# A change to a kernel

A Trainium2 kernel in raw Bass. Each change is traced through the code before it is run; then its result is given, and at the end why.

## The inputs

From the reference program:

~~~python
D_MODEL = 1024
BATCH = 1
SEQ = 512
DEPTH = 1
SGU_WIDTH = D_MODEL
SGU_GROUPS = 8
SGU_GROUP_DIM = SGU_WIDTH // SGU_GROUPS
CHUNK = 128
HEAD_DIM = 64
N_Q_HEADS = D_MODEL // HEAD_DIM
N_KV_HEADS = N_Q_HEADS // 4
Q_PER_KV = N_Q_HEADS // N_KV_HEADS
WINDOW = 128
BLOCK = 128
ROPE_DIM = HEAD_DIM // 4
ROPE_THETA = 500000.0
ATTN_WIDTH = N_Q_HEADS * HEAD_DIM
KV_WIDTH = N_KV_HEADS * HEAD_DIM
D_FF = 4 * D_MODEL
EPS = 1e-6
IN_SPLITS = (SGU_WIDTH, SGU_WIDTH, ATTN_WIDTH, KV_WIDTH, KV_WIDTH, D_MODEL, D_MODEL)
IN_WIDTH = sum(IN_SPLITS)
kernel_name = "hybrid_gated_sgu_swa_sink_block"
_drawn_inputs = setup_inputs
def setup_inputs(seed: int = 0) -> dict:
    key = jax.random.key(seed)
    ks = jax.random.split(key, 20)
    f32 = jnp.float32
    def nrm(k, shape, scale):
        return jax.random.normal(k, shape, dtype=f32) * scale
    def gain(k, shape):
        return 1.0 + 0.05 * jax.random.normal(k, shape, dtype=f32)
    x = jax.random.normal(ks[0], (BATCH, SEQ, D_MODEL), dtype=f32)
    offset = jax.random.randint(ks[1], (BATCH, 1), 0, 4096, dtype=jnp.int32)
    positions = offset + jnp.arange(SEQ, dtype=jnp.int32)[None, :]
    return {
        "x": x,
        "positions": positions,
        "w_in": nrm(ks[2], (DEPTH, D_MODEL, IN_WIDTH), D_MODEL ** -0.5),
        "ln_v_gain": gain(ks[3], (DEPTH, SGU_WIDTH)),
        "ln_v_bias": nrm(ks[4], (DEPTH, SGU_WIDTH), 0.02),
        "w_spatial": nrm(ks[5], (DEPTH, SGU_GROUPS, CHUNK, CHUNK), CHUNK ** -0.5),
        "b_spatial": gain(ks[6], (DEPTH, SGU_GROUPS, CHUNK)),
        "sinks": nrm(ks[7], (DEPTH, N_Q_HEADS), 0.5),
        "w_a": nrm(ks[8], (DEPTH, SGU_WIDTH, D_MODEL), SGU_WIDTH ** -0.5),
        "w_b": nrm(ks[9], (DEPTH, ATTN_WIDTH, D_MODEL), ATTN_WIDTH ** -0.5),
        "w_o": nrm(ks[10], (DEPTH, D_MODEL, D_MODEL), D_MODEL ** -0.5),
        "norm_mix_pre": gain(ks[11], (DEPTH, D_MODEL)),
        "norm_mix_post": gain(ks[12], (DEPTH, D_MODEL)),
        "w_ff_in": nrm(ks[13], (DEPTH, D_MODEL, D_FF), D_MODEL ** -0.5),
        "w_ff_out": nrm(ks[14], (DEPTH, D_FF, D_MODEL), D_FF ** -0.5),
        "norm_ff_pre": gain(ks[15], (DEPTH, D_MODEL)),
        "norm_ff_post": gain(ks[16], (DEPTH, D_MODEL)),
    }
def setup_inputs(seed=0):
    import zlib
    import numpy as np
    out = dict(_drawn_inputs(seed))
    spreads = {}
    factors = {'ln_v_gain': 2.96, 'ln_v_bias': 7.304, 'sinks': 8.0}
    for name, (base, spread) in spreads.items():
        noise = np.random.default_rng([zlib.crc32(name.encode()), seed]).standard_normal(out[name].shape)
        drawn = base * np.exp(spread * noise) if base else spread * noise
        out[name] = __import__('jax').numpy.asarray(drawn.astype(out[name].dtype))
    for name, factor in factors.items():
        out[name] = (out[name] * factor).astype(out[name].dtype)
    return out
~~~

## The kernel

This version passes the check below. Parts that the changes do not touch are left out, as marked.

~~~python
from contextlib import ExitStack
import numpy as np
import concourse.bass as bass
from concourse import mybir
F32 = mybir.dt.float32
F32R = mybir.dt.float32r
I32 = mybir.dt.int32
ACT = mybir.ActivationFunctionType
ALU = mybir.AluOpType
P = 128
D = 1024
S = 512
TT = S // P
KT = D // P
HD = 64
NQ = D // HD
NKV = NQ // 4
QPK = NQ // NKV
NH = NQ + 2 * NKV
ROT = HD // 4 // 2
GROUPS = 8
FF = 4 * D
IN_W = 3 * D + 2 * NKV * HD + 2 * D
EPS = 1e-6
SCRATCH = 1024
ROOT_MEAN = D ** -0.5
NEG = -1e30
WARM_UP = 40
SLOTS = 4
UNIT = KT * P
COL = 512
C_U, C_V, C_Q = 0, D, 2 * D
C_KV = C_Q + D
C_GATES = C_KV + 2 * NKV * HD
U_QKV = 0
U_SIDE = U_QKV + 12
SIDE = 3 * KT
U_VSGU = U_SIDE + SIDE
U_WB = U_VSGU + 8
U_WA = U_WB + 8
U_WO = U_WA + 8
U_FF = U_WO + 8
CHUNKS = 4
FF_UNITS = FF // P // CHUNKS
PAIRS = FF_UNITS // 2
PRODUCTS = ["P1", "P5", "P6", "P7", "P4", "P3", "P2"]
ITEMS = FF_UNITS + 2 * len(PRODUCTS)
UNITS = U_FF + CHUNKS * ITEMS
LEFT = {"P1": 0, "P2": 1, "P4": 2, "P5": 3, "P6": 4, "P7": 5, "P3": 6}
ROTATING = ["P1", "P6", "P4", "P2"]
SUMS = ["T1a", "T1b", "T3a", "T2a", "T2b", "T3b", "T4a", "T4b"]
def item(c, n):
    return c * ITEMS + n
def product_item(c, name, h):
    return item(c, FF_UNITS + 2 * PRODUCTS.index(name) + h)
def up_slot(m):
    n = m % FF_UNITS
    return n if n < SLOTS else n % 2
def up_loads(m):
    return U_FF // SLOTS + sum(up_slot(x) == up_slot(m) for x in range(m + 1))
def ff_unit(m):
    return item(m // FF_UNITS, m % FF_UNITS)
def _pe_counts():
    unit_done, bank_done, n = {}, {}, 0
    def columns(first, units):
        nonlocal n
        for u in range(first, first + units):
            n += 1
            unit_done[u] = bank_done[u, 0] = n
    def rows(first, units, inside=SLOTS):
        nonlocal n
        last = first + units - 1
        for u in range(first, min(first + inside, last)):
            n += 1
            unit_done[u] = n
        if inside < units:
            for t in range(TT - 1):
                n += 1
                bank_done[last, t] = n
            for u in range(first + inside, last + 1):
                n += 1
                unit_done[u] = n
            bank_done[last, TT - 1] = n
        else:
            for t in range(TT):
                n += 1
                bank_done[last, t] = n
            unit_done[last] = n
    for b in range(3):
        rows(U_QKV + b * SLOTS, SLOTS)
    columns(U_SIDE, SIDE)
    for b in range(2):
        rows(U_VSGU + b * SLOTS, SLOTS)
    columns(U_WB, KT)
    columns(U_WA, KT)
    rows(U_WO, SLOTS)
    rows(U_WO + SLOTS, SLOTS, inside=0)
    for c in range(CHUNKS):
        columns(U_FF + item(c, 0), FF_UNITS)
        for name in PRODUCTS:
            u = U_FF + product_item(c, name, 0)
            if (c, name) != (CHUNKS - 1, PRODUCTS[-1]):
                n += 1
                unit_done[u] = n
            for p in range(2):
                n += 1
                bank_done[u + 1, p] = n
            unit_done[u + 1] = n
    return unit_done, bank_done
UNIT_DONE, BANK_DONE = _pe_counts()
BLOCK_COUNTS = SLOTS - 1 + TT
A_SIDE = 2 * TT
A_VSGU = A_SIDE + SIDE
A_WO = A_VSGU + 2 * TT
A_FF = A_WO + TT
V_KV = 0
V_WB = V_KV + TT
V_WA = V_WB + KT
V_WO = V_WA + KT
V_FF = V_WO + TT
Q_MIX = TT - 1
T_QK = TT
T_FF = T_QK + KT + NKV
SIDE_AHEAD = 4
STEPS = TT * NKV
SLOT_COUNT = STEPS + 2
SIDE_K_STEPS = (SIDE - SIDE_AHEAD) * KT
WO_ORDER = {
# ... lines 129 to 135 left out
def _before(kind, other):
    order = WO_ORDER["act"]
    return [sum(k == other for k, _ in order[:order.index((kind, t))]) for t in range(TT)]
SQX_BEFORE, SQ_BEFORE = _before("sq", "sqx"), _before("sqx", "sq")
def k_steps_until(slot):
    light, heavy, drain = 7, 10, 6
    if slot >= STEPS:
        return SIDE_K_STEPS - (SLOT_COUNT - 1 - slot) * drain
    return light * min(slot + 1, NKV) + heavy * max(slot + 1 - NKV, 0)
def side_finished(slot):
    before = k_steps_until(slot - 1) // KT if slot else 0
    return range(SIDE_AHEAD + before, SIDE_AHEAD + k_steps_until(slot) // KT)
def mix_groups_after(unit):
    return {3: [0, 1], 4: [2, 3], 5: [4, 5], 6: [6, 7]}.get(unit, [])
def _two_pi_parts():
    rest, parts = 2 * np.pi, []
    for low in (-9, -21, -33):
        part = np.floor(rest * 2.0 ** -low) * 2.0 ** low
        parts.append(float(part))
        rest -= part
    return parts + [float(np.float32(rest))]
TWO_PI = _two_pi_parts()
ROUND = 1.5 * 2.0 ** 23
PI32 = 3.1415925
INV_FREQ = [float(np.float32(500000.0 ** (-2 * i / (2 * ROT)))) for i in range(ROT)]
def hybrid_block(nc, x, positions, w_in, ln_v_gain, ln_v_bias, w_spatial, b_spatial, sinks, w_a, w_b,
# ... lines 162 to 165 left out
    def rows(w):
        return w[0].rearrange("(k p) n -> p k n", p=P)
    w_in_v, w_a_v, w_b_v, w_o_v = rows(w_in), rows(w_a), rows(w_b), rows(w_o)
    w_ff_in_v, w_ff_out_v = rows(w_ff_in), rows(w_ff_out)
    with ExitStack() as ctx:
        def sem(name):
            return ctx.enter_context(nc.semaphore(name))
        def keep(name, shape, dt=F32):
            return ctx.enter_context(nc.sbuf_tensor(name, shape, dt))
        w_hi = keep("w_hi", [P, SLOTS, UNIT], F32R)
        w_lo = keep("w_lo", [P, SLOTS, UNIT], F32R)
        actB_hi = keep("actB_hi", [P, KT, S], F32R)
        actB_lo = keep("actB_lo", [P, KT, S], F32R)
        def group(stack, spec):
            return [stack.enter_context(nc.sbuf_tensor(n, s, d)) for n, s, d in spec]
# ... lines 181 to 184 left out
        ctx.enter_context(nc.sbuf_tensor("region_a", [P, 2 * KT * S], F32))
        w_raw = keep("w_raw", [P, SLOTS, UNIT])
# ... lines 187 to 244 left out
        ctx.enter_context(nc.sbuf_tensor("region_b", [P, 26624], F32))
        acc = ctx.enter_context(nc.psum_tensor("acc", [P, 4, COL], F32))
        aux = ctx.enter_context(nc.psum_tensor("aux", [P, 4, COL], F32))
# ... lines 248 to 255 left out
        w_loaded = [sem(f"w_loaded{j}") for j in range(SLOTS)]
        stored = sem("stored")
        hi_made, lo_made = sem("hi_made"), sem("lo_made")
        pe_done, acc_to_act, acc_to_dve = sem("pe_done"), sem("acc_to_act"), sem("acc_to_dve")
# ... lines 260 to 273 left out
        pT_masked = sem("pT_masked")
        o_done, o_part_made, o_sum_made = sem("o_done"), sem("o_part_made"), sem("o_sum_made")
        o_hi_made, o_lo_made = sem("o_hi_made"), sem("o_lo_made")
        sig_made, u_made, ln_summed = sem("sig_made"), sem("u_made"), sem("ln_summed")
        ws_turned, ws_copied = sem("ws_turned"), sem("ws_copied")
        ln_var, v_normed = sem("ln_var"), sem("v_normed")
        mix_done, a_made, a_hi, a_lo = sem("mix_done"), sem("a_made"), sem("a_hi"), sem("a_lo")
        merged, merged_hi, merged_lo = sem("merged"), sem("merged_hi"), sem("merged_lo")
        x1_made = sem("x1_made")
        down_loaded = [sem(f"down_loaded{j}") for j in range(PAIRS)]
        relu_made, sq_made, s_made, t_made = sem("relu_made"), sem("sq_made"), sem("s_made"), sem("t_made")
        op_hi_made, op_lo_made = sem("op_hi_made"), sem("op_lo_made")
        taken, merge_step = sem("taken"), sem("merge_step")
        ff_ready, ff_squared, gained, y_made = sem("ff_ready"), sem("ff_squared"), sem("gained"), sem("y_made")
        dve_step, act_step, pool_step = sem("dve_step"), sem("act_step"), sem("pool_step")
        q_pair = (actA_hi, actA_lo)
        t_raw = w_raw[:, 2:4].rearrange("p a (j n) -> p (a j) n", n=COL)
        def right_raw(name, h):
            pairs = slice(2 * h, 2 * h + 2)
            if name in ("P5", "P6", "P4"):
                return t_raw[:, pairs]
            row, col = {"P1": (0, 0), "P7": (0, 1), "P2": (1, 0), "P3": (1, 1)}[name]
            return down_raw[:, pairs, row, col * COL:(col + 1) * COL]
        block = ctx.enter_context(nc.Block())
        def stationary(ring, j):
            return ring[:, j].rearrange("p (k n) -> p k n", k=KT)
        def moving(ring, j):
            return ring[:, j].rearrange("p (k n) -> p k n", n=COL)
        @block.sync
        def _(sp):
            def slot_free(u):
                sp.wait_ge(lo_made, u - SLOTS + 1)
            def load_columns(j, w, col):
                sp.dma_start(stationary(w_raw, j), w[:, 0:KT, col]).then_inc(w_loaded[j], 16)
            def load_rows(j, w, k, col):
                sp.dma_start(moving(w_raw, j), w[:, k:k + 2, col]).then_inc(w_loaded[j], 16)
            def load_x(t):
                sp.dma_start(x0[:, t], x_v[:, t]).then_inc(x_in[t], 16)
# ... lines 312 to 339 left out
            sp.dma_start(ln_b[:], ln_v_bias[0:1, :].to_broadcast([P, D])).then_inc(sgu_in, 16)
            sp.dma_start(b_s[:], b_spatial[0:1].to_broadcast([P, GROUPS, P])).then_inc(sgu_in, 16)
            with sp.Fori(0, 2) as i:
                for j in range(SLOTS):
                    slot_free(i * SLOTS + (U_WB + j))
                    load_columns(j, w_b_v, bass.ds(i * (SLOTS * P) + j * P, P))
            with sp.Fori(0, 2) as i:
                for j in range(SLOTS):
                    slot_free(i * SLOTS + (U_WA + j))
                    load_columns(j, w_a_v, bass.ds(i * (SLOTS * P) + j * P, P))
            sp.wait_ge(a_made, GROUPS)
            sp.dma_start(x1[:], x_v[:, :, :]).then_inc(x_again, 16)
            sp.dma_start(g_mix_post[:], norm_mix_post[0:1, :].to_broadcast([P, D])).then_inc(wo_in, 16)
            sp.dma_start(g_ff_pre[:], norm_ff_pre[0:1, :].to_broadcast([P, D])).then_inc(wo_in, 16)
            with sp.Fori(0, 2) as b:
                for j in range(SLOTS):
                    slot_free(b * SLOTS + (U_WO + j))
                    load_rows(j, w_o_v, 2 * j, bass.ds(b * COL, COL))
            def load_up(m):
                c, n = divmod(m, FF_UNITS)
                if n >= SLOTS:
                    sp.wait_ge(lo_made, U_FF + ff_unit(m - 4 if n < 6 else m - 2) + 1)
                elif c == 0:
                    slot_free(U_FF + m)
                elif n < 2:
                    sp.wait_ge(lo_made, U_FF + ff_unit(c * FF_UNITS - 2 + n) + 1)
                else:
                    sp.wait_ge(lo_made, U_FF + product_item(c - 1, "P4", n - 2) + 1)
                load_columns(up_slot(m), w_ff_in_v, slice(m * P, (m + 1) * P))
            def load_down(c, j):
                if c:
                    sp.wait_ge(lo_made, U_FF + item(c, 0))
                elif j >= 2:
                    sp.wait_ge(turned, T_FF + TT)
                k = c * FF_UNITS + 2 * j
                sp.dma_start(down_raw[:, j], w_ff_out_v[:, k:k + 2, :]).then_inc(down_loaded[j], 16)
            for c in range(CHUNKS):
                for n in range(6):
                    load_up(c * FF_UNITS + n)
                if c == 0:
                    sp.wait_ge(a_lo, GROUPS)
                load_down(c, 0)
                load_down(c, 1)
                load_up(c * FF_UNITS + 6)
                load_down(c, 2)
                load_up(c * FF_UNITS + 7)
                load_down(c, 3)
                if c == 0:
                    sp.wait_ge(pe_done, UNIT_DONE[U_FF - 1])
                    sp.dma_start(g_ff_post[:], norm_ff_post[0:1, :].to_broadcast([P, D])).then_inc(g_ff_in, 16)
            for n, t in enumerate((2, 3)):
                sp.wait_ge(y_made, n + 1)
                sp.dma_start(out_v[:, t], x1[:, t]).then_inc(stored, 16)
            for n, (t, h) in enumerate(((0, 1), (0, 0), (1, 1), (1, 0))):
                cols = slice(h * COL, (h + 1) * COL)
                sp.wait_ge(y_made, 2 + n + 1)
# ... lines 396 to 398 left out
        def _(pool):
            steps = [0]
            def after(ins):
                steps[0] += 1
                ins.then_inc(pool_step, 1)
                pool.wait_ge(pool_step, steps[0])
            after(nc.gpsimd.memset(neg_half[:], -0.5))
            after(nc.gpsimd.memset(ident[:], 0.0))
            nc.gpsimd.affine_select(out=ident[:], in_=ident[:], compare_op=ALU.not_equal, fill=1.0, base=0,
                                    pattern=[[-1, P]], channel_multiplier=1).then_inc(pool_consts, 1)
            def power(norm, t, signal):
                nc.gpsimd.tensor_tensor(rstd[:, norm, t:t + 1], var_eps[:, norm, t:t + 1], neg_half[:],
                                        ALU.pow).then_inc(signal, 1)
            def inv_sqrt(mean, norm, t, signal):
                after(nc.gpsimd.tensor_scalar(var_eps[:, norm, t:t + 1], mean, EPS, None, ALU.add))
                power(norm, t, signal)
            for t in range(TT):
                pool.wait_ge(ssq_act if t else ssq_dve, max(t, 1))
                inv_sqrt(ssq[:, 0, t:t + 1], 0, t, rstd_made)
            for i in range(ROT):
# ... lines 419 to 425 left out
            def part(pT, block):
                pattern, sign, op = ([[0, QPK], [-1, P]], 1, ALU.is_gt) if block == 0 else (
                    [[0, QPK], [1, P]], -1, ALU.is_ge)
                return nc.gpsimd.affine_select(out=pT[:, block].rearrange("p (h q) -> p h q", q=P),
                                               in_=pT[:, 1].rearrange("p (h q) -> p h q", q=P), compare_op=op,
                                               fill=0.0, base=0, pattern=pattern, channel_multiplier=sign)
            for s in range(NKV, STEPS):
                pool.wait_ge(pT_hi_made, s + 1)
                after(part(pT_hi, 0))
                pool.wait_ge(pT_lo_made, s + 1)
                part(pT_hi, 1)
                part(pT_lo, 0).then_inc(pT_masked, 1)
                pool.wait_ge(pT_masked, 2 * (s - NKV) + 1)
                part(pT_lo, 1).then_inc(pT_masked, 1)
            pool.wait_ge(ws_copied, 2)
            nc.gpsimd.affine_select(out=w_mix[:], in_=w_mix[:], compare_op=ALU.is_ge, fill=0.0, base=0,
                                    pattern=[[0, GROUPS], [1, P]], channel_multiplier=-1).then_inc(w_mix_made, 1)
            for t in range(TT):
                pool.wait_ge(ln_var, t + 1)
                inv_sqrt(ln_mv[:, t, 1:2], 1, t, rstd_made)
            def halves(part, norm, t, signal):
                after(nc.gpsimd.tensor_tensor(var_eps[:, norm, t:t + 1], ssq_eps[:, part // 4, t:t + 1],
                                              ssq[:, part + 1, t:t + 1], ALU.add))
                power(norm, t, signal)
            def first_half(part, counted):
                pool.wait_ge(ssq_act, counted)
                after(nc.gpsimd.tensor_scalar(ssq_eps[:, part // 4], ssq[:, part], EPS, None, ALU.add))
            first_half(1, Q_MIX + TT)
            for kind, t in WO_ORDER["pool"]:
                if kind == "mix":
                    pool.wait_ge(ssq_act, Q_MIX + TT + t + 1)
                    halves(1, 2, t, rstd_mix)
                else:
                    pool.wait_ge(ssq_x1, t + 1)
                    inv_sqrt(ssq[:, 3, t:t + 1], 3, t, rstd_x1)
            for first, n in ((2, 0), (0, 4)):
                pair = slice(first, first + 2)
                pool.wait_ge(ff_squared, n + 2)
                after(nc.gpsimd.tensor_scalar(ssq_eps[:, 1, pair], ssq[:, 5, pair], EPS, None, ALU.add))
                for p in range(2):
                    t = first + p
                    pool.wait_ge(ff_squared, n + 3 + p)
                    after(nc.gpsimd.tensor_tensor(var_eps[:, 4, t:t + 1], ssq_eps[:, 1, t:t + 1],
                                                  ssq[:, 4, t:t + 1], ALU.add))
                    power(4, t, rstd_ff)
        @block.scalar
        def _(act):
            def round_unit(j, loads, used):
                act.wait_ge(w_loaded[j], loads)
                if used is not None:
                    act.wait_ge(pe_done, used)
                nc.scalar.activation(w_hi[:, j], w_raw[:, j], ACT.Copy).then_inc(hi_made, 1)
            def hi_of(u):
                round_unit(u % SLOTS, 16 * (u // SLOTS + 1), UNIT_DONE[u - SLOTS] if u >= SLOTS else None)
            def hi_after(i, u, per=SLOTS):
                counts = UNIT_DONE[u + per] - UNIT_DONE[u]
                round_unit(u % SLOTS, i * (16 * per // SLOTS) + 16 * (u // SLOTS + 2), i * counts + UNIT_DONE[u])
            act.dma_start(pos_i[:], pos_v, allow_slow_non_contiguous=True).then_inc(consts_in, 16)
            act.dma_start(sink_b[:], sinks[0:1, :].to_broadcast([P, NQ])).then_inc(consts_in, 16)
            def turned_tile(t):
                p = 2 * (t % 2)
                return aux[:, p:p + 2].rearrange("p a (k s) -> p (a k) s", s=P)
            def turn_hi(base, t, hi):
                act.wait_ge(turned, base + t + 1)
                nc.scalar.activation(hi[:, :, t * P:(t + 1) * P], turned_tile(t), ACT.Copy).then_inc(turned_hi, 1)
            def square(t):
                act.wait_ge(x_in[t], 16)
                if t > 1:
                    act.wait_ge(ssq_act, t - 1)
                nc.scalar.activation(probs[:].rearrange("p h k -> p (h k)"), x0[:, t], ACT.Square, scale=ROOT_MEAN,
                                     accum_out=ssq[:, 0, t:t + 1]).then_inc(ssq_act, 1)
# ... lines 497 to 510 left out
            def q_out(b, t):
                act.wait_ge(pe_done, BANK_DONE[(b + 1) * SLOTS - 1, t])
                nc.scalar.activation(qk[:, t, b * 8:(b + 1) * 8, :], acc[:, t].rearrange("p (h d) -> p h d", d=HD),
                                     ACT.Copy, scale=HD ** -0.5).then_inc(acc_to_act, 1)
# ... lines 515 to 529 left out
            def side_out(n):
                act.wait_ge(pe_done, UNIT_DONE[U_SIDE + n])
                dst = gates[:, n] if n < 2 * KT else u_sb[:, n - 2 * KT]
                nc.scalar.activation(dst, acc[:, n % 2], ACT.Copy).then_inc(acc_to_act, 1)
                hi_of(U_SIDE + n + SLOTS)
# ... lines 535 to 599 left out
            for n in range(KT):
                hi_of(U_WB + n + SLOTS)
                for g in mix_groups_after(n):
                    act.wait_ge(a_made, g + 1)
                    nc.scalar.activation(actB_hi[:, g], u_sb[:, g], ACT.Copy).then_inc(a_hi, 1)
            with act.Fori(0, 2) as i:
                for j in range(SLOTS):
                    act.wait_ge(merged, i * SLOTS + (j + 1))
                    nc.scalar.activation(actA_hi[:, bass.ds(i * SLOTS + j, 1)].rearrange("p k s -> p (k s)"),
                                         gates[:, bass.ds(i * SLOTS + j, 1)].rearrange("p k s -> p (k s)"),
                                         ACT.Copy).then_inc(merged_hi, 1)
                    hi_after(i, U_WA + j)
            for j in range(SLOTS):
                if j == SLOTS - 1:
                    for t in range(TT):
                        act.wait_ge(pe_done, BANK_DONE[U_WO + SLOTS - 1, t])
                        nc.scalar.activation(mix[:, t, 0:COL], acc[:, t], ACT.Copy).then_inc(acc_to_act, 1)
                hi_of(U_WO + SLOTS + j)
            def mix_square(part, t, src, signal):
                if part:
                    act.wait_ge(*part)
                nc.scalar.activation(junk_wo[:, 0:src.shape[1]], src, ACT.Square, scale=ROOT_MEAN,
                                     accum_out=ssq[:, t[0], t[1]:t[1] + 1]).then_inc(signal, 1)
# ... lines 623 to 626 left out
            for kind, t in WO_ORDER["act"]:
                if kind == "sq":
                    act.wait_ge(pe_done, BANK_DONE[U_FF - 1, t])
                    if t:
                        act.wait_ge(ssq_x1, min(t, SQX_BEFORE[t]))
                    mix_square((ssq_act, Q_MIX + TT + t), (2, t), acc[:, t], ssq_act)
                elif kind == "sqx":
                    act.wait_ge(x1_made, t + 1)
                    act.wait_ge(ssq_act, Q_MIX + TT + SQ_BEFORE[t])
                    mix_square((ssq_x1, t) if t else None, (3, t), x1[:, t], ssq_x1)
                elif kind == "turn":
                    turn_hi(T_FF, t, actB_hi)
                else:
                    hi_of(U_FF + t)
            def hi_up(m):
                j = up_slot(m)
                act.wait_ge(w_loaded[j], 16 * up_loads(m))
                r = ff_unit(m)
                act.wait_ge(pe_done, UNIT_DONE[U_FF + r - SLOTS])
                nc.scalar.activation(w_hi[:, r % SLOTS], w_raw[:, j], ACT.Copy).then_inc(hi_made, 1)
            def hi_down(c, name, h):
                if name == "P1":
                    act.wait_ge(down_loaded[2 * h], 16 * (c + 1))
                    act.wait_ge(down_loaded[2 * h + 1], 16 * (c + 1))
                elif name in ("P5", "P6", "P7", "P4"):
                    made = {"P5": "T1", "P6": "T2", "P7": "T3", "P4": "T4"}[name] + "ab"[h]
                    act.wait_ge(t_made, c * len(SUMS) + SUMS.index(made) + 1)
                r = product_item(c, name, h)
                act.wait_ge(pe_done, UNIT_DONE[U_FF + r - SLOTS])
                nc.scalar.activation(moving(w_hi, r % SLOTS), right_raw(name, h), ACT.Copy).then_inc(hi_made, 1)
            def hi_ahead(r):
                c, n = divmod(r + SLOTS, ITEMS)
                if c == CHUNKS:
                    return
                if n < FF_UNITS:
                    hi_up(c * FF_UNITS + n)
                else:
                    k, h = divmod(n - FF_UNITS, 2)
                    hi_down(c, PRODUCTS[k], h)
            def ff_square(n, src, half, t):
                act.wait_ge(ff_ready, n + 1)
                if n:
                    act.wait_ge(ff_squared, n)
                nc.scalar.activation(ff_act[:, 0], src, ACT.Square, scale=ROOT_MEAN,
                                     accum_out=ssq[:, 4 + half, t:t + 1]).then_inc(ff_squared, 1)
            for c in range(CHUNKS):
                for n in range(FF_UNITS):
                    m, j = c * FF_UNITS + n, n // 2
                    act.wait_ge(pe_done, UNIT_DONE[U_FF + item(c, n)])
                    if m >= 4:
                        act.wait_ge(op_lo_made, 3 * ((m - 4) // 2 + 1))
# ... lines 678 to 681 left out
                    if n % 2 == 0:
                        nc.scalar.activation(op_hi[:, j, 0], ff_act[:, m % 4, 0:2 * P],
                                             ACT.Copy).then_inc(op_hi_made, 1)
                    else:
                        nc.scalar.activation(op_hi[:, j, 1:3].rearrange("p a s -> p (a s)"), ff_act[:, m % 4],
                                             ACT.Copy).then_inc(op_hi_made, 1)
                        act.wait_ge(s_made, 4 * (c * PAIRS + j + 1))
                        nc.scalar.activation(op_hi[:, j, 3:7].rearrange("p a s -> p (a s)"),
                                             s_raw[:].rearrange("p a s -> p (a s)"),
                                             ACT.Copy).then_inc(op_hi_made, 1)
                for name in PRODUCTS:
                    hi_ahead(product_item(c, name, 0))
                    if c == 0 and name in ROTATING:
                        dst = {"P1": sum1, "P6": sum6, "P4": sum4, "P2": sum2}[name]
                        for p in range(2):
                            act.wait_ge(pe_done, BANK_DONE[U_FF + product_item(c, name, 1), p])
                            nc.scalar.activation(dst[:, p], acc[:, p], ACT.Copy).then_inc(taken, 1)
                    hi_ahead(product_item(c, name, 1))
                    if c == CHUNKS - 1 and name == "P3":
# ... lines 701 to 709 left out
        def _(dve):
            steps = [0]
            def after(ins):
                steps[0] += 1
                ins.then_inc(dve_step, 1)
                dve.wait_ge(dve_step, steps[0])
            def lo_of(u, j):
                dve.wait_ge(hi_made, u + 1)
                nc.vector.tensor_tensor(w_lo[:, j], w_raw[:, j], w_hi[:, j].bitcast(F32),
                                        ALU.subtract).then_inc(lo_made, 1)
            def turned_tile(t):
                p = 2 * (t % 2)
                return aux[:, p:p + 2].rearrange("p a (k s) -> p (a k) s", s=P)
            def turn_lo(base, t, hi, lo):
                dve.wait_ge(turned_hi, base + t + 1)
                at = (slice(None), slice(None), slice(t * P, (t + 1) * P))
                nc.vector.tensor_tensor(lo[at], turned_tile(t), hi[at].bitcast(F32), ALU.subtract).then_inc(turned_lo, 1)
# ... lines 727 to 729 left out
            def norm(t):
                dve.wait_ge(rstd_made, t + 1)
                nc.vector.scalar_tensor_tensor(x0[:, t], x0[:, t], rstd[:, 0, t:t + 1], g_pre[:], ALU.mult,
                                               ALU.mult).then_inc(normed, 1)
# ... lines 734 to 746 left out
            def stt(o, a, s, b, op0=ALU.mult, op1=ALU.add):
                after(nc.vector.scalar_tensor_tensor(o, a, s, b, op0, op1))
            def ts(o, a, s1, s2, op0, op1=ALU.bypass):
                if s2 is None:
                    after(nc.vector.tensor_scalar(o, a, s1, None, op0))
                else:
                    after(nc.vector.tensor_scalar(o, a, s1, s2, op0, op1))
# ... lines 754 to 884 left out
            def layer_norm(t):
                dve.wait_ge(ln_var, t + 1)
                after(nc.vector.scalar_tensor_tensor(v_sgu[:, t], v_sgu[:, t], ln_mv[:, t, 0:1], ln_g[:],
                                                     ALU.subtract, ALU.mult))
                dve.wait_ge(rstd_made, TT + t + 1)
                nc.vector.scalar_tensor_tensor(v_sgu[:, t], v_sgu[:, t], rstd[:, 1, t:t + 1], ln_b[:],
                                               ALU.mult, ALU.add).then_inc(v_normed, 1)
# ... lines 892 to 913 left out
            with dve.Fori(0, 2) as i:
                for j in range(SLOTS):
# ... lines 916 to 922 left out
                    nc.vector.tensor_tensor(actA_lo[:, dst].rearrange("p k s -> p (k s)"), at(0),
                                            actA_hi[:, dst].rearrange("p k s -> p (k s)").bitcast(F32),
                                            ALU.subtract).then_inc(merged_lo, 1)
                    lo_of(i * SLOTS + (U_WA + SLOTS + j), j)
            for j in range(SLOTS):
# ... lines 928 to 934 left out
            for kind, t in WO_ORDER["dve"]:
# ... lines 936 to 939 left out
                elif kind == "x1":
# ... lines 941 to 944 left out
                    nc.vector.scalar_tensor_tensor(x1[:, t], mix[:, t], rstd[:, 2, t:t + 1], x1[:, t], ALU.mult,
                                                   ALU.add).then_inc(x1_made, 1)
                elif kind == "norm":
                    dve.wait_ge(rstd_x1, t + 1)
# ... lines 949 to 951 left out
                elif kind == "turn":
                    turn_lo(T_FF, t, actB_hi, actB_lo)
                else:
                    lo_of(U_FF + t, t)
            def lo_ahead(r):
                r += SLOTS
                c, n = divmod(r, ITEMS)
                if c == CHUNKS:
                    return
                dve.wait_ge(hi_made, U_FF + r + 1)
                if n < FF_UNITS:
                    m = c * FF_UNITS + n
                    nc.vector.tensor_tensor(w_lo[:, r % SLOTS], w_raw[:, up_slot(m)],
                                            w_hi[:, r % SLOTS].bitcast(F32), ALU.subtract).then_inc(lo_made, 1)
                else:
                    k, h = divmod(n - FF_UNITS, 2)
                    nc.vector.tensor_tensor(moving(w_lo, r % SLOTS), right_raw(PRODUCTS[k], h),
                                            moving(w_hi, r % SLOTS).bitcast(F32), ALU.subtract).then_inc(lo_made, 1)
            def weight_sum(c, name):
                h = "ab".index(name[2])
                pairs = slice(2 * h, 2 * h + 2)
                t = t_raw[:, pairs]
                b11, b12 = down_raw[:, pairs, 0, 0:COL], down_raw[:, pairs, 0, COL:D]
                b21, b22 = down_raw[:, pairs, 1, 0:COL], down_raw[:, pairs, 1, COL:D]
                o, x, y = {"T1": (t, b12, b11), "T3": (b12, b22, b12), "T2": (t, b22, t), "T4": (t, t, b21)}[name[:2]]
                if name[:2] == "T1":
                    dve.wait_ge(down_loaded[2 * h], 16 * (c + 1))
                    dve.wait_ge(down_loaded[2 * h + 1], 16 * (c + 1))
                if name[:2] in ("T2", "T4"):
                    made = {"T2": "T1", "T4": "T2"}[name[:2]] + name[2]
                    dve.wait_ge(t_made, c * len(SUMS) + SUMS.index(made) + 1)
                nc.vector.tensor_tensor(o, x, y, ALU.subtract).then_inc(t_made, 1)
            merges = [0]
            def merge(o, a, b, op=ALU.add, signal=None):
                ins = nc.vector.tensor_tensor(o, a, b, op)
                if signal is not None:
                    ins.then_inc(signal, 1)
                else:
                    merges[0] += 1
                    ins.then_inc(merge_step, 1)
            def merged_so_far():
                dve.wait_ge(merge_step, merges[0])
            for c in range(CHUNKS):
                last = c == CHUNKS - 1
                for n in range(FF_UNITS):
# ... lines 997 to 1002 left out
                    if n % 2 == 0:
                        if m >= 2:
                            dve.wait_ge(op_hi_made, 3 * (c * PAIRS + j))
                        nc.vector.tensor_tensor(s_raw[:, 2], f[:, 0:2 * P], f[:, 2 * P:S],
                                                ALU.subtract).then_inc(s_made, 1)
                        if n == 2:
                            weight_sum(c, "T1a")
# ... lines 1010 to 1043 left out
                def bank_done(name, p):
                    dve.wait_ge(pe_done, BANK_DONE[U_FF + product_item(c, name, 1), p])
                def gain(n, src, half, t):
                    cols = slice(half * COL, (half + 1) * COL)
                    dve.wait_ge(ff_ready, n + 1)
                    nc.vector.tensor_tensor(down_raw[:, t, 0, cols], src, g_ff_post[:, cols],
                                            ALU.mult).then_inc(gained, 1)
# ... lines 1051 to 1119 left out
        def _(pe):
            def product(o, a, b, first, last):
                (a_hi, a_lo), (b_hi, b_lo) = a, b
                nc.tensor.matmul(o, a_hi, b_hi, start=first, stop=False)
                nc.tensor.matmul(o, a_hi, b_lo, start=False, stop=False)
                return nc.tensor.matmul(o, a_lo, b_hi, start=False, stop=last)
            def columns_unit(j, acts, bank, ks=range(KT)):
                hi, lo = stationary(w_hi, j), stationary(w_lo, j)
                for k in ks:
                    m = product(acc[:, bank], (hi[:, k], lo[:, k]), (acts[0][:, k], acts[1][:, k]),
                                k == 0, k == KT - 1)
                return m
            def rows_step(j, acts, k0, t, first, last):
                hi, lo = moving(w_hi, j), moving(w_lo, j)
                for q in range(2):
                    at = (slice(None), k0 + q, slice(t * P, (t + 1) * P))
                    m = product(acc[:, t], (acts[0][at], acts[1][at]), (hi[:, q], lo[:, q]),
                                first and q == 0, last and q == 1)
                return m
            def rows_block(acts, first_unit, units=SLOTS, bank_free=None, acts_ready=None):
                for n in range(units):
                    pe.wait_ge(lo_made, first_unit + (n + 1))
                    if acts_ready:
                        acts_ready(n)
                    for t in range(TT):
                        if n == 0 and bank_free:
                            bank_free(t)
                        m = rows_step(n % SLOTS, acts, 2 * n, t, n == 0, n == units - 1)
                        if n == units - 1 or t == TT - 1:
                            m.then_inc(pe_done, 1)
            actA, actB = (actA_hi, actA_lo), (actB_hi, actB_lo)
            def turn_tile(base, tile, t):
                pe.wait_ge(normed, (TT if base else 0) + t + 1)
                if t >= 2:
                    pe.wait_ge(turned_lo, base + t - 1)
                for k in range(KT):
                    m = nc.tensor.transpose(aux[:, 2 * (t % 2) + k // 4, (k % 4) * P:(k % 4 + 1) * P],
                                            tile[:, t, k * P:(k + 1) * P], ident[:])
                m.then_inc(turned, 1)
# ... lines 1159 to 1179 left out
            def side_k(n, k):
                if k == 0:
                    pe.wait_ge(lo_made, U_SIDE + n + 1)
                    if n < 2:
                        pe.wait_ge(acc_to_dve, V_KV + n + 1)
                    else:
                        pe.wait_ge(acc_to_act, A_SIDE + n - 1)
                m = columns_unit(n % SLOTS, actB, n % 2, [k])
                if k == KT - 1:
                    m.then_inc(pe_done, 1)
# ... lines 1190 to 1218 left out
            def turn_probs(s):
                pe.wait_ge(p_normed, s + 1)
                if s >= 2:
                    pe.wait_ge(pT_lo_made, s - 1)
                for h in range(QPK):
                    m = nc.tensor.transpose(aux[:, 2 + s % 2, P * h:P * h + P], probs[:, h, P:2 * P], ident[:])
                m.then_inc(pT_done, 1)
# ... lines 1226 to 1253 left out
            def vsgu_banks(t):
                if t < 2:
                    pe.wait_ge(acc_to_act, A_VSGU - 1 + t)
                else:
                    pe.wait_ge(o_sum_made, STEPS - 3 + t)
# ... lines 1259 to 1294 left out
            def half_unit(j, tokens):
                for k in range(KT):
                    hi, lo = stationary(w_hi, j)[:, k], stationary(w_lo, j)[:, k]
                    m = product(acc[:, j, tokens], (hi, lo), (actB_hi[:, k, tokens], actB_lo[:, k, tokens]),
                                k == 0, k == KT - 1)
                return m
# ... lines 1301 to 1310 left out
            for j in range(SLOTS):
                pe.wait_ge(lo_made, U_FF + j + 1)
                pe.wait_ge(acc_to_dve, V_WO + j + 1)
                pe.wait_ge(turned_lo, T_FF + 2)
# ... lines 1315 to 1317 left out
            for j in range(SLOTS):
                pe.wait_ge(turned_lo, T_FF + TT)
                half_unit(j, slice(2 * P, S)).then_inc(pe_done, 1)
            BANKS = {"P1": acc[:, 0:2], "P6": acc[:, 0:2], "P4": acc[:, 0:2], "P2": acc[:, 0:2],
                     "P5": acc[:, 2:4], "P7": aux[:, 0:2], "P3": aux[:, 2:4]}
            def bank_free(c, name, p):
                if name in ROTATING:
                    n = 2 * ROTATING.index(name) + p
                    if n < 2:
                        pe.wait_ge(relu_made, (c + 1) * FF_UNITS - 1 + p)
                    elif name == "P2" and c == CHUNKS - 1:
                        pe.wait_ge(ff_ready, 3 + p)
                    else:
                        pe.wait_ge(taken, 8 * c + n - 1)
                elif c == 0 and name == "P5":
                    pe.wait_ge(relu_made, FF_UNITS - 1 + p)
            def item_product(c, name, h, p):
                r = product_item(c, name, h)
                resident = name not in ROTATING
                for jj in range(2):
                    j = 2 * h + jj
                    at = (slice(None), j, LEFT[name], slice(p * P, (p + 1) * P))
                    hi, lo = moving(w_hi, r % SLOTS)[:, jj], moving(w_lo, r % SLOTS)[:, jj]
                    m = product(BANKS[name][:, p], (op_hi[at], op_lo[at]), (hi, lo),
                                j == 0 and (not resident or c == 0),
                                j == PAIRS - 1 and (not resident or c == CHUNKS - 1))
                return m
            def operands(c, name, h):
                pe.wait_ge(lo_made, U_FF + product_item(c, name, h) + 1)
                pe.wait_ge(op_lo_made, 3 * (c * PAIRS + 2 * h + 1) + {"P1": 1, "P4": 2, "P2": 2}.get(name, 3))
            for c in range(CHUNKS):
                for n in range(FF_UNITS if c else FF_UNITS - SLOTS):
                    if c == 0:
                        n += SLOTS
                    pe.wait_ge(lo_made, U_FF + item(c, n) + 1)
                    if c == 0:
                        pe.wait_ge(relu_made, n - 3)
                    elif n < 2:
                        pe.wait_ge(taken, 8 * c - 1 + n)
                    else:
                        pe.wait_ge(relu_made, c * FF_UNITS + n - 1)
                    m = columns_unit(item(c, n) % SLOTS, actB, n % (4 if c == 0 else 2))
                    m.then_inc(pe_done, 1)
                for name in PRODUCTS:
                    if (c, name) == (CHUNKS - 1, PRODUCTS[-1]):
                        for p in range(2):
                            bank_free(c, name, p)
                            for h in range(2):
                                if p == 0:
                                    operands(c, name, h)
                                m = item_product(c, name, h, p)
                            m.then_inc(pe_done, 1)
                        continue
                    for h in range(2):
                        operands(c, name, h)
                        for p in range(2):
# ... lines 1374 to 1376 left out
                            if h or p:
                                m.then_inc(pe_done, 1)
INPUTS = ["x", "positions", "w_in", "ln_v_gain", "ln_v_bias", "w_spatial", "b_spatial", "sinks", "w_a", "w_b",
          "w_o", "norm_mix_pre", "norm_mix_post", "w_ff_in", "w_ff_out", "norm_ff_pre", "norm_ff_post"]
def kernel(**inputs):
# ... lines 1382 to 1385 left out
    for name in INPUTS:
        a = np.ascontiguousarray(inputs[name])
        arrays[f"in_{name}"] = a
        args.append(nc.dram_tensor(f"in_{name}", a.shape, mybir.dt.from_np(a.dtype), kind="ExternalInput").ap())
    result = nc.dram_tensor("out", (1, S, D), F32, kind="ExternalOutput").ap()
# ... lines 1391 to 1394 left out
~~~

## The check

Each version is built for the chip and then run in the instruction-level simulator with its race detector on. The run must end, and the outputs must be finite and agree with the reference within bounds. A version can fail by a data race, a semaphore race, a deadlock, NaN or inf, wrong values, a read of memory that it has not written, or a refusal by the build. The simulator fills memory that was never written with NaN and refuses most reads of bytes that still belong to an earlier tile. The race detector takes semaphore waits and drains, with what follows from them, as order. Queue order serves between TensorE's matmuls and transposes, except in the row-tile case below; on another engine it does not order a compute instruction's write after an earlier compute instruction's read, whatever the distance. It also counts as data races, when nothing orders them, two engines on one PSUM bank and 32-partition quadrant, reads included; two matmuls from different row tiles of one tiling mode into one bank and quadrant; and two Pool instructions in which different Q7 cores both read or both write the same 16 partitions, the cores being counted from each operand's start partition. A wait on an engine's compute instruction covers its earlier compute instructions. Most reads of SBUF or PSUM bytes last written under another tensor's name are refused, padding included.

## Change 1, to the kernel above

~~~diff
--- before.py
+++ after.py
@@ -22,7 +22,7 @@
 FF = 4 * D
 IN_W = 3 * D + 2 * NKV * HD + 2 * D
 EPS = 1e-6
-SCRATCH = 1024
+SCRATCH = 4096
 ROOT_MEAN = D ** -0.5
 NEG = -1e30
 WARM_UP = 40
@@ -53,11 +53,12 @@
     return c * ITEMS + n
 def product_item(c, name, h):
     return item(c, FF_UNITS + 2 * PRODUCTS.index(name) + h)
-def up_slot(m):
-    n = m % FF_UNITS
-    return n if n < SLOTS else n % 2
-def up_loads(m):
-    return U_FF // SLOTS + sum(up_slot(x) == up_slot(m) for x in range(m + 1))
+def halves_made(r):
+    c, n = divmod(r, ITEMS)
+    return U_FF + SLOTS + c * 2 * len(PRODUCTS) + max(n - FF_UNITS + 1, 0)
+def slot_use(m):
+    r = ff_unit(m)
+    return 16 * sum(ff_unit(x) % SLOTS == r % SLOTS for x in range(SLOTS, m + 1))
 def ff_unit(m):
     return item(m // FF_UNITS, m % FF_UNITS)
 def _pe_counts():
@@ -280,6 +281,9 @@
         mix_done, a_made, a_hi, a_lo = sem("mix_done"), sem("a_made"), sem("a_hi"), sem("a_lo")
         merged, merged_hi, merged_lo = sem("merged"), sem("merged_hi"), sem("merged_lo")
         x1_made = sem("x1_made")
+        up_hi = [sem(f"up_hi{j}") for j in range(SLOTS)]
+        up_lo = [sem(f"up_lo{j}") for j in range(SLOTS)]
+        neg_made = sem("neg_made")
         down_loaded = [sem(f"down_loaded{j}") for j in range(PAIRS)]
         relu_made, sq_made, s_made, t_made = sem("relu_made"), sem("sq_made"), sem("s_made"), sem("t_made")
         op_hi_made, op_lo_made = sem("op_hi_made"), sem("op_lo_made")
@@ -355,35 +359,21 @@
                 for j in range(SLOTS):
                     slot_free(b * SLOTS + (U_WO + j))
                     load_rows(j, w_o_v, 2 * j, bass.ds(b * COL, COL))
-            def load_up(m):
-                c, n = divmod(m, FF_UNITS)
-                if n >= SLOTS:
-                    sp.wait_ge(lo_made, U_FF + ff_unit(m - 4 if n < 6 else m - 2) + 1)
-                elif c == 0:
-                    slot_free(U_FF + m)
-                elif n < 2:
-                    sp.wait_ge(lo_made, U_FF + ff_unit(c * FF_UNITS - 2 + n) + 1)
-                else:
-                    sp.wait_ge(lo_made, U_FF + product_item(c - 1, "P4", n - 2) + 1)
-                load_columns(up_slot(m), w_ff_in_v, slice(m * P, (m + 1) * P))
             def load_down(c, j):
                 if c:
-                    sp.wait_ge(lo_made, U_FF + item(c, 0))
+                    sp.wait_ge(lo_made, halves_made(item(c, 0) - 1))
+                    sp.wait_ge(pe_done, UNIT_DONE[U_FF + item(c, j // 2)])
                 elif j >= 2:
                     sp.wait_ge(turned, T_FF + TT)
                 k = c * FF_UNITS + 2 * j
                 sp.dma_start(down_raw[:, j], w_ff_out_v[:, k:k + 2, :]).then_inc(down_loaded[j], 16)
+            for m in range(SLOTS):
+                slot_free(U_FF + m)
+                load_columns(m, w_ff_in_v, slice(m * P, (m + 1) * P))
+            sp.wait_ge(a_lo, GROUPS)
             for c in range(CHUNKS):
-                for n in range(6):
-                    load_up(c * FF_UNITS + n)
-                if c == 0:
-                    sp.wait_ge(a_lo, GROUPS)
-                load_down(c, 0)
-                load_down(c, 1)
-                load_up(c * FF_UNITS + 6)
-                load_down(c, 2)
-                load_up(c * FF_UNITS + 7)
-                load_down(c, 3)
+                for j in range(PAIRS):
+                    load_down(c, j)
                 if c == 0:
                     sp.wait_ge(pe_done, UNIT_DONE[U_FF - 1])
                     sp.dma_start(g_ff_post[:], norm_ff_post[0:1, :].to_broadcast([P, D])).then_inc(g_ff_in, 16)
@@ -458,6 +448,24 @@
                 else:
                     pool.wait_ge(ssq_x1, t + 1)
                     inv_sqrt(ssq[:, 3, t:t + 1], 3, t, rstd_x1)
+            def up_columns(m):
+                return w_ff_in_v[:, 0:KT, m * P:(m + 1) * P]
+            def load_hi(m):
+                r = ff_unit(m)
+                pool.wait_ge(pe_done, UNIT_DONE[U_FF + r - SLOTS])
+                nc.gpsimd.dma_start(stationary(w_hi, r % SLOTS), up_columns(m)).then_inc(up_hi[r % SLOTS], 16)
+            def add_lo(m):
+                r = ff_unit(m)
+                pool.wait_ge(neg_made, m - SLOTS + 1)
+                nc.gpsimd.dma_start(stationary(w_lo, r % SLOTS), up_columns(m),
+                                    accum_op=ALU.add).then_inc(up_lo[r % SLOTS], 16)
+            for c in range(CHUNKS):
+                tiles = range(SLOTS if c == 0 else c * FF_UNITS, (c + 1) * FF_UNITS)
+                load_hi(tiles[0])
+                for m in tiles:
+                    if m + 1 in tiles:
+                        load_hi(m + 1)
+                    add_lo(m)
             for first, n in ((2, 0), (0, 4)):
                 pair = slice(first, first + 2)
                 pool.wait_ge(ff_squared, n + 2)
@@ -638,12 +646,10 @@
                     turn_hi(T_FF, t, actB_hi)
                 else:
                     hi_of(U_FF + t)
-            def hi_up(m):
-                j = up_slot(m)
-                act.wait_ge(w_loaded[j], 16 * up_loads(m))
-                r = ff_unit(m)
-                act.wait_ge(pe_done, UNIT_DONE[U_FF + r - SLOTS])
-                nc.scalar.activation(w_hi[:, r % SLOTS], w_raw[:, j], ACT.Copy).then_inc(hi_made, 1)
+            def negate_up(m):
+                j = ff_unit(m) % SLOTS
+                act.wait_ge(up_hi[j], slot_use(m))
+                nc.scalar.activation(w_lo[:, j], w_hi[:, j].bitcast(F32), ACT.Copy, scale=-1.0).then_inc(neg_made, 1)
             def hi_down(c, name, h):
                 if name == "P1":
                     act.wait_ge(down_loaded[2 * h], 16 * (c + 1))
@@ -659,7 +665,7 @@
                 if c == CHUNKS:
                     return
                 if n < FF_UNITS:
-                    hi_up(c * FF_UNITS + n)
+                    negate_up(c * FF_UNITS + n)
                 else:
                     k, h = divmod(n - FF_UNITS, 2)
                     hi_down(c, PRODUCTS[k], h)
@@ -958,15 +964,12 @@
                 c, n = divmod(r, ITEMS)
                 if c == CHUNKS:
                     return
-                dve.wait_ge(hi_made, U_FF + r + 1)
                 if n < FF_UNITS:
-                    m = c * FF_UNITS + n
-                    nc.vector.tensor_tensor(w_lo[:, r % SLOTS], w_raw[:, up_slot(m)],
-                                            w_hi[:, r % SLOTS].bitcast(F32), ALU.subtract).then_inc(lo_made, 1)
-                else:
-                    k, h = divmod(n - FF_UNITS, 2)
-                    nc.vector.tensor_tensor(moving(w_lo, r % SLOTS), right_raw(PRODUCTS[k], h),
-                                            moving(w_hi, r % SLOTS).bitcast(F32), ALU.subtract).then_inc(lo_made, 1)
+                    return
+                dve.wait_ge(hi_made, halves_made(r))
+                k, h = divmod(n - FF_UNITS, 2)
+                nc.vector.tensor_tensor(moving(w_lo, r % SLOTS), right_raw(PRODUCTS[k], h),
+                                        moving(w_hi, r % SLOTS).bitcast(F32), ALU.subtract).then_inc(lo_made, 1)
             def weight_sum(c, name):
                 h = "ab".index(name[2])
                 pairs = slice(2 * h, 2 * h + 2)
@@ -1343,13 +1346,13 @@
                                 j == PAIRS - 1 and (not resident or c == CHUNKS - 1))
                 return m
             def operands(c, name, h):
-                pe.wait_ge(lo_made, U_FF + product_item(c, name, h) + 1)
+                pe.wait_ge(lo_made, halves_made(product_item(c, name, h)))
                 pe.wait_ge(op_lo_made, 3 * (c * PAIRS + 2 * h + 1) + {"P1": 1, "P4": 2, "P2": 2}.get(name, 3))
             for c in range(CHUNKS):
                 for n in range(FF_UNITS if c else FF_UNITS - SLOTS):
                     if c == 0:
                         n += SLOTS
-                    pe.wait_ge(lo_made, U_FF + item(c, n) + 1)
+                    pe.wait_ge(up_lo[item(c, n) % SLOTS], slot_use(c * FF_UNITS + n))
                     if c == 0:
                         pe.wait_ge(relu_made, n - 3)
                     elif n < 2:
~~~

### Trace

1. The hunks, in order.
 - `SCRATCH` goes from 1024 to 4096.
 - `up_slot`/`up_loads` give way to `halves_made(r)` and `slot_use(m)`.
 - New semaphores: `up_hi[4]`, `up_lo[4]`, `neg_made`.
 - SP: `load_up` goes; units 0 to 3 still load into `w_raw`; `load_down` gets new counts and a `pe_done` wait.
 - Pool: casting DMAs into `w_hi` and accumulating DMAs into `w_lo`, units 4 to 31.
 - ACT: `hi_up` becomes `negate_up`.
 - DVE: `lo_ahead` returns for up units and waits on `halves_made(r)` for products.
 - PE: product waits use `halves_made`; up units wait on `up_lo`.

2. Scratch: 3072 more bytes per partition. Printed tensors: `w_hi`, `w_lo`, `actB_hi`, `actB_lo` and `w_raw` at 16384 each make 81920; `region_a` 32768; `region_b` 106496. Together 221184. With 4096 of scratch that is 225280, against 229376 active bytes, so at most 4096 remain for the small tensors. Their declarations lie in lines 181 to 244, left out, so the total cannot be formed. This stays a residual risk.

3. Counts on `hi_made`/`lo_made`. After `hi_of(U_FF+3)` each stands at U_FF+4. `FF_UNITS`=8 and there are 14 product halves, so `ITEMS`=22. Item 8 (P1a, c=0) gives U_FF+4+0+1, the next increment. Item 21 gives U_FF+18. For c=1, item 30 gives U_FF+4+14+1=U_FF+19. The last, item 87, gives U_FF+4+42+14=U_FF+60, matching 4+56 increments. Any waits on these two in left-out lines (997-1002, 1010-1043) cannot be checked.

4. `slot_use`. m=4: r=4, slot 0, 16. m=7: slot 3, 16. m=8: r=22, slot 2; x=6 and x=8 give 32. m=9: slot 3, 32. m=10: r=24, slot 0, x=4 and 10, 32. m=31: r=73, slot 1, and the sum counts each earlier use of that slot. Each DMA adds 16 to its slot's semaphore, so the numbers agree.

5. Could two DMAs in flight share one semaphore? `load_hi` for a slot waits `pe_done` for r-4, the previous use of that slot. If that was an up unit from 4 on, PE had waited `up_lo`, whose DMA followed `neg_made`, whose instruction followed `up_hi`. If it was a product, the slot's last up unit is earlier still. Each old wait is passed before the next increment is issued, so only one set of 16 is open.

6. Hazards on the slot's bytes. `load_hi(4)` waits `UNIT_DONE[U_FF+0]`. PE used `w_hi[0]`/`w_lo[0]` after `lo_made`, which follows DVE's read of `w_hi` and ACT's write. `negate_up(4)` waits `up_hi[0]>=16`, so it inherits the PE order before writing `w_lo[0]`. `add_lo(4)` waits `neg_made>=1`, and ACT negates in m order. PE waits `up_lo[0]>=16`, which brings in both DMAs and the negation. For P1a (item 8, slot 0) ACT waits `UNIT_DONE` of item 4 and DVE follows `hi_made`, so their overwrites come after PE's reads. The accumulate has no other access to its bytes in between, as the Trainium skill's DMA page demands.

7. Is the Pool queue able to block? c=0: load 4, load 5, add 4, load 6, add 5, load 7, add 6, add 7. The loads need units 0 to 3 only. c=1: load 8 needs P3a of c=0, load 9 P3b, then add 8; load 10 needs P2a, then add 9; load 11 needs P2b, then add 10; load 12 needs item(1,0), whose add 8 was issued before; load 15 needs item(1,3), whose add 11 comes before it. Chunk 3 repeats this. ACT reaches `negate_up(8)` in `hi_ahead(P3a)` after that bank work; P3b and P2a need halves rounded earlier, and P2's banks need `taken` from P4, already past on ACT in c=0. For later chunks the `taken` increments are in left-out lines, on an engine that no longer waits for up units. No cycle found. Pool's `ff_squared` waits come after the loop, and its `rstd_x1` work before it.

8. `load_down`, c=1. `halves_made(21)`=U_FF+18: every product half of chunk 0 was subtracted, so ACT's and DVE's reads of `down_raw` and `t_raw` are over; DVE's sums precede. The extra wait for item(1,0), then item(1,1), depends on no down tile: `T1a` comes at n=2, P1a's rounding later. No cycle.

9. `t_raw` is `w_raw[:, 2:4]`. The removed loads once stood between P4's readers and the next `T1a`. Does anything order `T1a` of c=1 after DVE's own read for P4a? `T1a` waits `down_loaded[0]` and `[1]` at 32; those DMAs waited U_FF+18. Closed. For c=0, T1a at n=2 overwrites slot 2, last read for unit U_FF+2. PE waited `lo_made` U_FF+3 before that unit, ACT waits its `pe_done`, and DVE's n=2 work uses what ACT then makes; the DVE wait itself lies in lines 997-1002.

10. Waits removed from DVE: `hi_made` for up units, at n=0..3 and at P3/P2. Does `op_lo` of the next chunk lose its order after P2's reads? ACT waits `pe_done` for item(c,n), issued after P2, before producing the values DVE consumes. T3a writes `b12` in place after T1a read it: ACT's P5a rounding waits `t_made` for T1a and DVE's P5a subtraction waits that `hi_made`, unchanged. Exact positions of the sums are partly left out.

11. Chunk 0 downs. Tiles 0 and 1 formerly followed waits to U_FF+2; now `slot_free(U_FF+3)` gives U_FF, plus `a_lo>=GROUPS`. U_FF already follows all merges and both w_o halves' rounding. Tiles 2 and 3 keep `turned`. `down_raw`'s placement is left out; the retained explicit waits name its apparent earlier owners. `g_ff_post` keeps its `pe_done` wait.

12. Operand legality. float32 DRAM into float32r SBUF is a cast; the Trainium skill's DMA page allows cast and accumulate only from GpSimd, and both are issued there. Shapes are [128,8,128] on each side, last dim contiguous. `-w_hi` is already rounded, so ACT's F32R output keeps it. The accumulate gives w-hi if the sum is formed before rounding. If the source were rounded to float32r first, lo would be zero. The Trainium skill does not say how cast and accumulate combine, so neither refusal nor this loss can be ruled out.

13. Weighing: every count, slot reuse and queue order in printed lines closes. The riskiest new access is the accumulating DMA into `w_lo`, ordered by `pool.wait_ge(neg_made, m - SLOTS + 1)` and consumed behind `up_lo`. What remains is space, the combined cast and accumulate, and unseen DVE lines. A pass is the likelier forecast, with a build refusal or loss of precision behind it.

Verdict before the run: it passes the check (chance of passing: 69 in 100).

### Result

The version passed the check. It also gave the right result on a Trainium2 chip.

## Why change 1 passed

A near version deadlocked:

~~~text
DeadlockException: Deadlock detected!
simulate(): machine quiescent with 11 timeline(s) still parked — deadlock:
  Core 0: PL waits for PE, PE waits for PL.
  The program has branches, so an instruction said to be still to come may never run.
  Core 0: PL is stuck at I-633 (DMACopy, kernel.py:456): pe_done (Sem118) is 96 and must be >= 113. PE I-6092 (Matmult, kernel.py:1126) would add 1, but comes 24 instructions after I-6068, where PE is stuck; 107 more instructions would add to it.
[cut]
~~~

From that version to this one:

~~~diff
--- before.py
+++ after.py
@@ -460,9 +460,11 @@
                 nc.gpsimd.dma_start(stationary(w_lo, r % SLOTS), up_columns(m),
                                     accum_op=ALU.add).then_inc(up_lo[r % SLOTS], 16)
-            load_hi(SLOTS)
-            for m in range(SLOTS, FF // P):
-                if m + 1 < FF // P:
-                    load_hi(m + 1)
-                add_lo(m)
+            for c in range(CHUNKS):
+                tiles = range(SLOTS if c == 0 else c * FF_UNITS, (c + 1) * FF_UNITS)
+                load_hi(tiles[0])
+                for m in tiles:
+                    if m + 1 in tiles:
+                        load_hi(m + 1)
+                    add_lo(m)
             for first, n in ((2, 0), (0, 4)):
                 pair = slice(first, first + 2)
~~~

The easiest place to break is Pool's in-order queue. A `load_hi` waits for PE, and the `add_lo` behind it feeds PE.

Recounting `_pe_counts`, `pe_done` stands at 89 before the feed-forward units. Up unit 6 brings it to 96 and unit 7 to 97. Each product then adds 3, so P3a gives 113.

The near version issued `load_hi(m + 1)` before `add_lo(m)` across chunks. At m=7, `load_hi(8)` waits `UNIT_DONE[U_FF + 22 - 4]`, which is P3a, or 113. `add_lo(7)` stood behind it, and PE's unit 7 waits `up_lo[3]` for exactly that DMA.

The message fits. `pe_done` is 96 and must be 113. The next increment is 24 instructions on, the 24 matmuls of one unit, and 107 more follow it (204 - 97). That PE's parked wait is the one on `up_lo[3]` is read from the code; the shown part does not name it.

Here `if m + 1 in tiles` keeps m+1 inside the chunk, so `add_lo(7)` is issued before `load_hi(8)`. Within chunk 1, `load_hi(12)` needs unit 8, whose `add_lo(8)` was issued earlier. The deciding rule, that a blocked wait holds all later work on its queue, is borne out by the message.

The trace in hindsight. The forecast was right. Step 7 decided it: it walked Pool's order and found each add issued before the load that depends on its unit. Step 10 raises "T3a writes `b12` in place after T1a read it" but answers with P5a's waits. T1a's `t_made`, ACT's P5a rounding and DVE's wait on that `hi_made` order the pair only if T3a is issued after P5a's subtraction, and T3a's place is in lines left out. Step 2 rests on left-out declarations and on taking `SCRATCH` as bytes per partition. Steps 3, 7, 9, 10 and 11 also lean partly on left-out lines. The result settles space and the build's acceptance of a casting, accumulating DMA. It shows values within bounds in the simulator and right on the chip; how exact the low part is was not measured separately.

To carry over. When DMAs that wait for PE and DMAs that feed PE share one issuing queue, list them in issue order and check at each chunk boundary that no prefetch waits for PE work that needs a DMA still behind it.
